# RWKV recurrence, per-chunk preparation: chunk-end decay factors for the state update derived from already scaled keys, with small elementwise work moved to GpSimd

A Trainium2 kernel in Tile, reviewed for correctness before it was run.

## The reference

~~~python
import math
import jax
import jax.numpy as jnp
from jax import lax
import numpy as np
D_MODEL = 1024
BATCH = 1
SEQ = 512
DEPTH = 2
HEAD_DIM = 64
GRID_W = 64
N_MEM = 256
A_HEADS = 8
A_WIDTH = A_HEADS * HEAD_DIM
A_GROUPS = ((128, 1), (512, 4), (2048, 16))
BAND_BLOCK = 64
B_HEADS = 8
B_WIDTH = B_HEADS * HEAD_DIM
B_DECAY_LORA = 64
B_ICLR_LORA = 64
B_GN_EPS = 64e-5
B_MIX_COLS = 3 * B_WIDTH + 2 * B_DECAY_LORA + 2 * B_ICLR_LORA
C_HEADS = 8
C_KV_HEADS = 2
C_REP = C_HEADS // C_KV_HEADS
C_WIDTH = C_HEADS * HEAD_DIM
C_KV_WIDTH = C_KV_HEADS * HEAD_DIM
ROPE_THETA = 10000.0
D_HEADS = 4
D_VDIM = 2 * HEAD_DIM
D_QK_WIDTH = D_HEADS * 2 * HEAD_DIM
D_V_WIDTH = D_HEADS * D_VDIM
M_HEADS = 4
M_WIDTH = M_HEADS * HEAD_DIM
NUM_BUCKETS = 32
REL_MAX_DISTANCE = 1024
QBLK = 128
N_BRANCHES = 5
A_SPLIT = (A_WIDTH, A_WIDTH, A_WIDTH, A_WIDTH)
B_SPLIT = (B_WIDTH, B_WIDTH, B_WIDTH, 2 * B_DECAY_LORA, 2 * B_ICLR_LORA, B_WIDTH)
C_SPLIT = (C_WIDTH, C_KV_WIDTH, C_KV_WIDTH, C_WIDTH)
D_SPLIT = (D_QK_WIDTH, D_QK_WIDTH, D_V_WIDTH, D_V_WIDTH)
M_SPLIT = (M_WIDTH, M_WIDTH)
BRANCH_WIDTHS = (A_WIDTH, B_WIDTH, C_WIDTH, D_V_WIDTH, M_WIDTH)
F32 = jnp.float32
NEG_INF = -1e30
kernel_name = 'hybrid_gated_parallel_encoder'
def split_last(t, sizes):
    parts, start = [], 0
    for size in sizes:
        parts.append(t[..., start:start + size])
        start += size
    return parts
def to_heads(t, n_heads):
    b, s, _ = t.shape
    return t.reshape(b, s, n_heads, -1).transpose(0, 2, 1, 3)
def from_heads(t):
    b, h, s, d = t.shape
    return t.transpose(0, 2, 1, 3).reshape(b, s, h * d)
def layer_norm(t, g, b, eps=1e-5):
    tf = t.astype(F32)
    mu = jnp.mean(tf, -1, keepdims=True)
    var = jnp.mean(jnp.square(tf - mu), -1, keepdims=True)
    return ((tf - mu) * lax.rsqrt(var + eps) * g + b).astype(t.dtype)
def rms_norm(t, g, eps=1e-6):
    tf = t.astype(F32)
    return (tf * lax.rsqrt(jnp.mean(jnp.square(tf), -1, keepdims=True) + eps) * g).astype(t.dtype)
def rel_bucket(rel):
    nb = NUM_BUCKETS // 2
    max_exact = nb // 2
    n = jnp.abs(rel)
    nf = jnp.maximum(n, 1).astype(F32)
    large = max_exact + (jnp.log(nf / max_exact) / math.log(REL_MAX_DISTANCE / max_exact)
                         * (nb - max_exact)).astype(jnp.int32)
    large = jnp.minimum(large, nb - 1)
    return jnp.where(rel > 0, nb, 0) + jnp.where(n < max_exact, n, large)
def dilated_branch(q, k, v, table, window, dil):
    b, h, s, d = q.shape
    radius = window // (2 * dil)
    L = s // dil
    nblk = -(-L // BAND_BLOCK)
    lp = nblk * BAND_BLOCK
    kw = BAND_BLOCK + 2 * radius
    def strided(t):
        return t.reshape(b, h, L, dil, d).swapaxes(2, 3)
    qs = jnp.pad(strided(q), ((0, 0), (0, 0), (0, 0), (0, lp - L), (0, 0)))
    kpad = ((0, 0), (0, 0), (0, 0), (radius, radius + lp - L), (0, 0))
    ks = jnp.pad(strided(k), kpad)
    vs = jnp.pad(strided(v), kpad)
    qb = qs.reshape(b, h, dil, nblk, BAND_BLOCK, d)
    idx = (jnp.arange(nblk) * BAND_BLOCK)[:, None] + jnp.arange(kw)[None, :]
    kb = ks[:, :, :, idx]
    vb = vs[:, :, :, idx]
    off = jnp.arange(kw)[None, :] - radius - jnp.arange(BAND_BLOCK)[:, None]
    bias = jnp.moveaxis(table[rel_bucket(off * dil)], -1, 0).astype(F32)
    kpos = idx - radius
    valid = (jnp.abs(off) <= radius)[None] & ((kpos >= 0) & (kpos < L))[:, None, :]
    logits = jnp.einsum('bhrnqd,bhrnkd->bhrnqk', qb, kb).astype(F32) * (d ** -0.5) + bias[:, None, None]
    logits = jnp.where(valid, logits, NEG_INF)
    m = jnp.max(logits, -1, keepdims=True)
    e = jnp.exp(logits - m)
    den = jnp.sum(e, -1, keepdims=True)
    o = jnp.einsum('bhrnqk,bhrnkd->bhrnqd', e, vb.astype(F32)) / den
    lse = (m + jnp.log(den))[..., 0]
    o = o.reshape(b, h, dil, lp, d)[:, :, :, :L].swapaxes(2, 3).reshape(b, h, s, d)
    lse = lse.reshape(b, h, dil, lp)[..., :L].swapaxes(2, 3).reshape(b, h, s)
    return o, lse
def mixer_dilated(pa, table_a):
    q, k, v, g = split_last(pa, A_SPLIT)
    q, k, v = (to_heads(t, A_HEADS) for t in (q, k, v))
    outs, lses = [], []
    for window, dil in A_GROUPS:
        o, lse = dilated_branch(q, k, v, table_a, window, dil)
        outs.append(o)
        lses.append(lse)
    wts = jax.nn.softmax(jnp.stack(lses), axis=0)
    o = jnp.sum(wts[..., None] * jnp.stack(outs), axis=0)
    return from_heads(o).astype(pa.dtype) * jax.nn.silu(g)
def rwkv7_step(state, inp):
    r, w, k, v, a, bb = inp
    sa = jnp.einsum('bhij,bhj->bhi', state, a)
    state = state * w[:, :, None, :] + sa[..., None] * bb[:, :, None, :] + v[..., None] * k[:, :, None, :]
    return state, jnp.einsum('bhij,bhj->bhi', state, r)
def mixer_rwkv(pb, mu, w0, w_up, a0, a_up, k_k, k_a, r_k, ln_g, ln_b):
    b, s, _ = pb.shape
    xm, g = pb[..., :B_MIX_COLS], pb[..., B_MIX_COLS:]
    prev = jnp.pad(xm[:, :-1], ((0, 0), (1, 0), (0, 0)))
    nxt = jnp.pad(xm[:, 1:], ((0, 0), (0, 1), (0, 0)))
    xm = xm + mu[0] * (prev - xm) + mu[1] * (nxt - xm)
    r, k, v, wd, ad = (t.astype(F32) for t in split_last(xm, B_SPLIT[:5]))
    wd = wd.reshape(b, s, 2, B_DECAY_LORA)
    ad = ad.reshape(b, s, 2, B_ICLR_LORA)
    w_log = -jax.nn.softplus(-(w0 + jnp.einsum('bser,erc->bsec', jnp.tanh(wd), w_up))) - 0.5
    decay = jnp.exp(-jnp.exp(w_log.astype(F32)))
    a = jax.nn.sigmoid((a0 + jnp.einsum('bser,erc->bsec', ad, a_up)).astype(F32))
    kk = (k * k_k).reshape(b, s, B_HEADS, HEAD_DIM)
    kk = (kk / jnp.maximum(jnp.linalg.norm(kk, axis=-1, keepdims=True), 1e-12)).reshape(b, s, B_WIDTH)
    def seq_heads(t):
        return t.reshape(b, s, B_HEADS, HEAD_DIM).transpose(1, 0, 2, 3)
    rh, vh, ah = seq_heads(r), seq_heads(v), seq_heads(-kk)
    ys, bonuses = [], []
    for e, rev in ((0, False), (1, True)):
        ke = k * (1.0 + (a[:, :, e] - 1.0) * k_a)
        be = kk * a[:, :, e]
        xs = (rh, seq_heads(decay[:, :, e]), seq_heads(ke), vh, ah, seq_heads(be))
        _, ye = lax.scan(rwkv7_step, jnp.zeros((b, B_HEADS, HEAD_DIM, HEAD_DIM), F32), xs, reverse=rev)
        ys.append(ye)
        bonuses.append(jnp.sum((r * ke * r_k.reshape(-1)).reshape(b, s, B_HEADS, HEAD_DIM), -1, keepdims=True))
    y = (ys[0] + ys[1]).transpose(1, 0, 2, 3)
    mu_y = jnp.mean(y, -1, keepdims=True)
    var_y = jnp.mean(jnp.square(y - mu_y), -1, keepdims=True)
    gn = ((y - mu_y) * lax.rsqrt(var_y + B_GN_EPS)).reshape(b, s, B_WIDTH) * ln_g + ln_b
    bonus = ((bonuses[0] + bonuses[1]) * v.reshape(b, s, B_HEADS, HEAD_DIM)).reshape(b, s, B_WIDTH)
    return (gn + bonus).astype(pb.dtype) * jax.nn.silu(g)
def axial_rope(t, row, col):
    d = t.shape[-1]
    half = d // 2
    qtr = half // 2
    freqs = ROPE_THETA ** (-(jnp.arange(qtr, dtype=F32) / qtr))
    def rot(u, pos):
        ang = pos.astype(F32)[:, None] * freqs[None, :]
        c, sn = jnp.cos(ang), jnp.sin(ang)
        u1, u2 = u[..., :qtr], u[..., qtr:]
        return jnp.concatenate([u1 * c - u2 * sn, u1 * sn + u2 * c], -1)
    tf = t.astype(F32)
    return jnp.concatenate([rot(tf[..., :half], row), rot(tf[..., half:], col)], -1).astype(t.dtype)
def mixer_axial_gqa(pc, qn_g, kn_g, row, col):
    b, s, _ = pc.shape
    q, k, v, g = split_last(pc, C_SPLIT)
    q = axial_rope(rms_norm(q.reshape(b, s, C_HEADS, HEAD_DIM), qn_g).transpose(0, 2, 1, 3), row, col)
    k = axial_rope(rms_norm(k.reshape(b, s, C_KV_HEADS, HEAD_DIM), kn_g).transpose(0, 2, 1, 3), row, col)
    v = to_heads(v, C_KV_HEADS)
    q = q.reshape(b, C_KV_HEADS, C_REP, s, HEAD_DIM)
    scale = HEAD_DIM ** -0.5
    def block(i):
        qb = lax.dynamic_slice_in_dim(q, i * QBLK, QBLK, axis=3)
        p = jax.nn.softmax(jnp.einsum('bgrqd,bgkd->bgrqk', qb, k).astype(F32) * scale, axis=-1)
        return jnp.einsum('bgrqk,bgkd->bgrqd', p, v.astype(F32))
    o = lax.map(block, jnp.arange(s // QBLK))
    o = jnp.moveaxis(o, 0, 3).reshape(b, C_HEADS, s, HEAD_DIM)
    return from_heads(o).astype(pc.dtype) * jax.nn.silu(g)
def mixer_diff(pd, lam_params, subln_g, table_d, layer_idx):
    b, s, _ = pd.shape
    q, k, v, g = split_last(pd, D_SPLIT)
    q = q.reshape(b, s, D_HEADS, 2, HEAD_DIM).transpose(3, 0, 2, 1, 4)
    k = k.reshape(b, s, D_HEADS, 2, HEAD_DIM).transpose(3, 0, 2, 1, 4)
    v = to_heads(v, D_HEADS).astype(F32)
    lam_init = 0.8 - 0.6 * math.exp(-0.3 * layer_idx)
    lq1, lk1, lq2, lk2 = lam_params[0], lam_params[1], lam_params[2], lam_params[3]
    lam = (jnp.exp(jnp.sum(lq1 * lk1)) - jnp.exp(jnp.sum(lq2 * lk2)) + lam_init).astype(F32)
    scale = HEAD_DIM ** -0.5
    kpos = jnp.arange(s)
    def block(i):
        start = i * QBLK
        qb = lax.dynamic_slice_in_dim(q, start, QBLK, axis=3)
        rel = kpos[None, :] - (start + jnp.arange(QBLK))[:, None]
        bias = jnp.moveaxis(table_d[rel_bucket(rel)], -1, 0).astype(F32)
        p = jax.nn.softmax(jnp.einsum('cbhqd,cbhkd->cbhqk', qb, k).astype(F32) * scale + bias, axis=-1)
        return jnp.einsum('bhqk,bhkd->bhqd', p[0] - lam * p[1], v)
    o = lax.map(block, jnp.arange(s // QBLK))
    o = jnp.moveaxis(o, 0, 2).reshape(b, D_HEADS, s, D_VDIM)
    o = rms_norm(o, subln_g, eps=1e-5) * (1.0 - lam_init)
    return from_heads(o).astype(pd.dtype) * jax.nn.silu(g)
def mixer_memory(pm, mem, w_mem_kv):
    q, g = split_last(pm, M_SPLIT)
    q = to_heads(q, M_HEADS)
    km, vm = split_last(jnp.einsum('bmd,dc->bmc', mem, w_mem_kv), (M_WIDTH, M_WIDTH))
    km, vm = to_heads(km, M_HEADS), to_heads(vm, M_HEADS)
    p = jax.nn.softmax(jnp.einsum('bhqd,bhmd->bhqm', q, km).astype(F32) * (HEAD_DIM ** -0.5), axis=-1)
    o = jnp.einsum('bhqm,bhmd->bhqd', p, vm.astype(F32))
    return from_heads(o).astype(pm.dtype) * jax.nn.silu(g)
def gated_merge(h, branch_outs, w_branch, w_gate, b_gate):
    d = h.shape[-1]
    terms, start = [], 0
    for i, (o, wdt) in enumerate(zip(branch_outs, BRANCH_WIDTHS)):
        proj = jnp.einsum('bsc,cd->bsd', o, w_branch[start:start + wdt])
        gate = jax.nn.sigmoid(jnp.einsum('bsd,de->bse', h, w_gate[:, i * d:(i + 1) * d]) + b_gate[i * d:(i + 1) * d])
        terms.append(gate * proj)
        start += wdt
    return sum(terms[1:], terms[0])
def setup_inputs(seed: int = 0) -> dict:
    key = jax.random.key(seed)
    ks = jax.random.split(key, 28)
    d = D_MODEL
    in_cols = sum(A_SPLIT) + sum(B_SPLIT) + sum(C_SPLIT) + sum(D_SPLIT) + sum(M_SPLIT)
    beta = (8 * DEPTH) ** -0.25
    def nrm(k, shape, scale):
        return scale * jax.random.normal(k, shape, F32)
    w_branch = jnp.concatenate(
        [nrm(jax.random.fold_in(ks[21], i), (DEPTH, wdt, d), beta * wdt ** -0.5)
         for i, wdt in enumerate(BRANCH_WIDTHS)], axis=1)
    return {
        'x': nrm(ks[0], (BATCH, SEQ, d), 1.0),
        'mem': nrm(ks[1], (BATCH, N_MEM, d), 1.0),
        'ln_in_g': 1.0 + nrm(ks[2], (d,), 0.02),
        'ln_in_b': nrm(ks[3], (d,), 0.02),
        'rel_bias': nrm(ks[4], (NUM_BUCKETS, A_HEADS + D_HEADS), 0.5),
        'w_in': nrm(ks[5], (DEPTH, d, in_cols), d ** -0.5),
        'shift_mu': jax.random.uniform(ks[6], (DEPTH, 2, B_MIX_COLS), F32, 0.0, 0.5),
        'rwkv_w0': jax.random.uniform(ks[7], (DEPTH, 2, B_WIDTH), F32, -6.5, -1.0),
        'rwkv_w_up': nrm(ks[8], (DEPTH, 2, B_DECAY_LORA, B_WIDTH), 0.1),
        'rwkv_a0': nrm(ks[9], (DEPTH, 2, B_WIDTH), 0.1),
        'rwkv_a_up': nrm(ks[10], (DEPTH, 2, B_ICLR_LORA, B_WIDTH), 0.5 * B_ICLR_LORA ** -0.5),
        'rwkv_k_k': 0.85 + nrm(ks[11], (DEPTH, B_WIDTH), 0.05),
        'rwkv_k_a': 1.0 + nrm(ks[12], (DEPTH, B_WIDTH), 0.05),
        'rwkv_r_k': nrm(ks[13], (DEPTH, B_HEADS, HEAD_DIM), 0.1),
        'rwkv_ln_g': 1.0 + nrm(ks[14], (DEPTH, B_WIDTH), 0.02),
        'rwkv_ln_b': nrm(ks[15], (DEPTH, B_WIDTH), 0.02),
        'c_qnorm_g': 1.0 + nrm(ks[16], (DEPTH, HEAD_DIM), 0.02),
        'c_knorm_g': 1.0 + nrm(ks[17], (DEPTH, HEAD_DIM), 0.02),
        'd_lambda': nrm(ks[18], (DEPTH, 4, HEAD_DIM), 0.1),
        'd_subln_g': 1.0 + nrm(ks[19], (DEPTH, D_VDIM), 0.02),
        'w_mem_kv': nrm(ks[20], (DEPTH, d, 2 * M_WIDTH), d ** -0.5),
        'w_branch': w_branch,
        'w_gate': nrm(ks[22], (DEPTH, d, N_BRANCHES * d), d ** -0.5),
        'b_gate': nrm(ks[23], (DEPTH, N_BRANCHES * d), 0.1),
        'w_out': nrm(ks[24], (DEPTH, d, d), beta * d ** -0.5),
        'ln_g': 1.0 + nrm(ks[25], (DEPTH, d), 0.02),
        'ln_b': nrm(ks[26], (DEPTH, d), 0.02),
    }
def reference(x, mem, ln_in_g, ln_in_b, rel_bias, w_in, shift_mu, rwkv_w0, rwkv_w_up, rwkv_a0,
              rwkv_a_up, rwkv_k_k, rwkv_k_a, rwkv_r_k, rwkv_ln_g, rwkv_ln_b, c_qnorm_g, c_knorm_g,
              d_lambda, d_subln_g, w_mem_kv, w_branch, w_gate, b_gate, w_out, ln_g, ln_b):
    s = x.shape[1]
    rows = s // GRID_W
    row = jnp.repeat(jnp.arange(rows, dtype=jnp.int32), GRID_W)
    col = jnp.tile(jnp.arange(GRID_W, dtype=jnp.int32), rows)
    table_a = rel_bias[:, :A_HEADS]
    table_d = rel_bias[:, A_HEADS:]
    alpha = (2 * DEPTH) ** 0.25
    mixer_sizes = (sum(A_SPLIT), sum(B_SPLIT), sum(C_SPLIT), sum(D_SPLIT), sum(M_SPLIT))
    h = layer_norm(x, ln_in_g, ln_in_b)
    for l in range(DEPTH):
        p = jnp.einsum('bsd,dc->bsc', h, w_in[l])
        pa, pb, pc, pd, pm = split_last(p, mixer_sizes)
        o_a = mixer_dilated(pa, table_a)
        o_b = mixer_rwkv(pb, shift_mu[l], rwkv_w0[l], rwkv_w_up[l], rwkv_a0[l], rwkv_a_up[l],
                         rwkv_k_k[l], rwkv_k_a[l], rwkv_r_k[l], rwkv_ln_g[l], rwkv_ln_b[l])
        o_c = mixer_axial_gqa(pc, c_qnorm_g[l], c_knorm_g[l], row, col)
        o_d = mixer_diff(pd, d_lambda[l], d_subln_g[l], table_d, l)
        o_m = mixer_memory(pm, mem, w_mem_kv[l])
        y = gated_merge(h, (o_a, o_b, o_c, o_d, o_m), w_branch[l], w_gate[l], b_gate[l])
        out = jnp.einsum('bsd,de->bse', y, w_out[l])
        h = layer_norm(alpha * h + out, ln_g[l], ln_b[l])
    return h
_drawn_inputs = setup_inputs
def setup_inputs(seed=0):
    import zlib
    import numpy as np
    out = dict(_drawn_inputs(seed))
    spreads = {}
    factors = {'mem': 7.062,
     'ln_in_g': 2.744,
     'rel_bias': 3.467,
     'rwkv_w_up': 8.0,
     'rwkv_a0': 8.0,
     'rwkv_a_up': 4.469,
     'rwkv_k_k': 39.746,
     'rwkv_k_a': 8.0,
     'rwkv_r_k': 2.696,
     'rwkv_ln_g': 45.315,
     'rwkv_ln_b': 50.796,
     'c_qnorm_g': 34.001,
     'c_knorm_g': 28.616,
     'd_lambda': 4.527,
     'd_subln_g': 56.456,
     'w_mem_kv': 6.877,
     'b_gate': 8.0}
    for name, (base, spread) in spreads.items():
        noise = np.random.default_rng([zlib.crc32(name.encode()), seed]).standard_normal(out[name].shape)
        drawn = base * np.exp(spread * noise) if base else spread * noise
        out[name] = jnp.asarray(drawn.astype(out[name].dtype))
    for name, factor in factors.items():
        out[name] = (out[name] * factor).astype(out[name].dtype)
    return out
~~~

## The kernel before

This version passed the check below.

Parts that the change does not touch are left out, as marked.

~~~python
from contextlib import ExitStack
import numpy as np
import concourse.bass as bass
import concourse.tile as tile
from concourse import mybir
from concourse._compat import with_exitstack
F32 = mybir.dt.float32
F32R = mybir.dt.float32r
BF16 = mybir.dt.bfloat16
I32 = mybir.dt.int32
AF = mybir.ActivationFunctionType
ALU = mybir.AluOpType
PSUM = bass.MemoryType.PSUM
AX = mybir.AxisListType
L = 2
S = 512
DM = 1024
DVE, ACT = "vector", "scalar"
ALPHA = (2 * L) ** 0.25
CDEC = float(np.exp(-0.5))
_CW = {}
_off = 0
# ... lines 23 to 25 left out
NCST = _off
_CW["ones"], _CW["perm"] = (_off, 128), (_off + 128, 128)
_MW = {}
# ... lines 29 to 32 left out
NMSK = _off
_PW = {}
# ... lines 35 to 39 left out
NPAR = _off
@with_exitstack
def encoder_kernel(ctx: ExitStack, tc: tile.TileContext, x, mem, ln_in, rel_bias, w_in, par, w_up, a_up,
                   d_lambda, w_mem, w_branch, w_gate, w_out, lnp, cst, cossin, onehot, cnt, msk, out):
    nc = tc.nc
    const = ctx.enter_context(tc.tile_pool(name="const", bufs=1))
    big = ctx.enter_context(tc.tile_pool(name="big", bufs=1))
    wp = ctx.enter_context(tc.tile_pool(name="wp", bufs=1))
    pp = ctx.enter_context(tc.tile_pool(name="pp", bufs=1, space=PSUM))
    def ps_g():
        return pp.tile([128, 512], F32, name="pg", tag="pg", bufs=2)
    def ps_f():
        return pp.tile([128, 512], F32, name="pf", tag="pf", bufs=1)
    def ps_s():
        return pp.tile([128, 512], F32, name="psc", tag="psc", bufs=2)
    def ps_t():
        return pp.tile([128, 512], F32, name="pt", tag="pt", bufs=2)
    def ps_o():
        return pp.tile([128, 512], F32, name="po", tag="pm", bufs=1)
    def ps_m():
        return pp.tile([128, 512], F32, name="pm", tag="pm", bufs=1)
# ... lines 61 to 70 left out
    cs_t = const.tile([128, NCST], F32, name="cst")
# ... lines 72 to 79 left out
    eps_t = const.tile([128, 2], F32, name="eps")
    nc.vector.memset(eps_t[:, 0:1], 1e-5)
    nc.vector.memset(eps_t[:, 1:2], 64e-5)
    msk_t = const.tile([128, NMSK], BF16, name="msk")
    EPS5, EPSG = eps_t[:, 0:1], eps_t[:, 1:2]
    scr_h = nc.dram_tensor("scr_h", [S, DM], F32, kind="Internal").ap()
    scr_tab = nc.dram_tensor("scr_tab", [12, 1024], F32, kind="Internal").ap()
    scr_toe = nc.dram_tensor("scr_toe", [12, 128, 1024], F32, kind="Internal").ap()
    scr_kv = nc.dram_tensor("scr_kv", [L, 4, 128, 256], F32, kind="Internal").ap()
    scr_o = nc.dram_tensor("scr_o", [18, 128, 2, S], F32, kind="Internal").ap()
    def load_w(src, n, ch):
        r = []
        for o in range(0, n, 512):
            w = min(512, n - o)
            raw = wp.tile([128, 512], F32, name="wraw" + ch, tag="wraw" + ch, bufs=2)[:, :w]
# ... lines 95 to 97 left out
    def split_w(src, n, ch="r", raws=None):
        r = []
        for raw, w in raws or load_w(src, n, ch):
            hi = wp.tile([128, 512], F32R, name="whi" + ch, tag="whi" + ch, bufs=2)[:, :w]
            lo = wp.tile([128, 512], F32R, name="wlo" + ch, tag="wlo" + ch, bufs=2)[:, :w]
# ... lines 103 to 119 left out
    def new_hT():
        return big.tile([128, 2, 8, S], F32R, name="hT", tag="hT", bufs=1)
# ... lines 122 to 124 left out
    def proj_halves(pss, l, blks, hT, chs, ws):
        ws = ws or [split_w(w_in[l, b], 1024, ch) for b, ch in zip(blks, chs)]
        for sl in (slice(0, 256), slice(256, 512)):
            for ps, w in zip(pss, ws):
                gemm3(ps[:, sl], [(*wk(w, k), hT[:, 0, k, sl], hT[:, 1, k, sl]) for k in range(8)])
    def split2(hi, lo, src, scale=None):
        if scale is None:
            nc.scalar.copy(hi, src)
            tt(lo, src, f(hi), ALU.subtract)
        else:
            act(hi, src, AF.Copy, scale=scale)
            stt(lo, src, scale, f(hi), ALU.mult, ALU.subtract)
    def rsqrt(v):
        n = v.shape[-1]
        y = wp.tile([128, 8], F32, name="rsy", tag="rsy", bufs=2)[:, :n]
        a = wp.tile([128, 8], F32, name="rsa", tag="rsa", bufs=2)[:, :n]
        ts(y.bitcast(I32), v.bitcast(I32), -0.5, float(0x5f3759df), ALU.mult, ALU.add)
        stt(a, y, 0.375 ** 0.5, v, ALU.mult, ALU.mult)
        tt(a, a, y, ALU.mult)
        stt(a, a, 1.25 / 0.375 ** 0.5, a, ALU.subtract, ALU.mult)
        stt(y, a, 1.875, y, ALU.add, ALU.mult)
        stt(a, y, -0.5, v, ALU.mult, ALU.mult)
        tt(a, a, y, ALU.mult)
        stt(v, a, 1.5, y, ALU.add, ALU.mult)
    def inv_norm(sq, ps, sums, scale, eps, op=ALU.add):
        mm(ps, sums, sq, start=True, stop=True)
        if op == ALU.max:
            ts(sq, ps, eps, None, ALU.max)
            act(sq, sq, AF.Ln)
        else:
            act(sq, ps, AF.Ln, scale=scale, bias=eps)
        act(sq, sq, AF.Exp, scale=-0.5)
        return sq
    def inv_norm_tok(sq, scale, eps):
# ... lines 159 to 161 left out
        v = wp.tile([128, 8], F32, name="rsv", tag="rsv", bufs=2)
        ts(v, ps[:, :8], scale, eps, ALU.mult, ALU.add)
        rsqrt(v)
        nc.scalar.copy(sq.rearrange("p (b c) -> p b c", c=64), v.rearrange("p (b o) -> p b o", o=1).to_broadcast([128, 8, 64]))
        ps = ps_s()
        for b in range(4):
            nc.tensor.transpose(ps[:, b * 128:(b + 1) * 128], sq[:, b * 128:(b + 1) * 128], ident)
        return ps
    def layernorm(pool, xts, gb, hT, dst):
        n = len(xts)
        mv = pool.tile([128, 4, 2], F32, name="lnmv", tag="lnmv", bufs=2)
        for j, (xt, t) in enumerate(xts):
            st = pool.tile([128, 2, 6], F32, name="lnst", tag="lnst", bufs=2)
            for i in range(2):
                nc.vector.bn_stats(out=st[:, i, :], in_=xt[:, i * 512:(i + 1) * 512])
            nc.vector.bn_aggr(out=mv[:, j], in_=st)
        ts(mv[:, :n, 1], mv[:, :n, 1], 1e-5, None, ALU.add)
        rsqrt(mv[:, :n, 1])
        for j, (xt, t) in enumerate(xts):
            for sn in (slice(0, DM),) if hT is not None else (slice(0, 512), slice(512, DM)):
                stt(xt[:, sn], xt[:, sn], mv[:, j, 0:1], gb[:, 0, sn], ALU.subtract, ALU.mult)
                stt(xt[:, sn], xt[:, sn], mv[:, j, 1:2], gb[:, 1, sn], ALU.mult, ALU.add)
                nc.sync.dma_start(out=dst[t * 128:(t + 1) * 128, sn], in_=xt[:, sn])
            if hT is None:
                continue
            for j2 in range(2):
                ps = ps_t()
                for i in range(4):
                    nc.tensor.transpose(ps[:, i * 128:(i + 1) * 128],
                                        xt[:, (4 * j2 + i) * 128:(4 * j2 + i + 1) * 128], ident)
                sl = slice(t * 128, (t + 1) * 128)
                pv = ps.rearrange("p (k t) -> p k t", k=4)
                split2(hT[:, 0, 4 * j2:4 * j2 + 4, sl], hT[:, 1, 4 * j2:4 * j2 + 4, sl], pv)
    def load_gb(pool, src):
        gb = pool.tile([128, 2, DM], F32, name="lngb", tag="lngb", bufs=1)
# ... lines 197 to 199 left out
    mT = [big.tile([128, 2, 2, 256], F32R, name="mT", tag="o", bufs=4) for _ in range(4)]
    def memory_kv(l, b):
# ... lines 202 to 204 left out
        kv = wp.tile([128, S], F32, name="kv", tag="gt", bufs=1)[:, :256]
# ... lines 206 to 209 left out
    with tc.tile_pool(name="init", bufs=1) as ip:
        mts, xts = [], []
        def load_x(t):
            xt = ip.tile([128, DM], F32, name="xt", tag="xt", bufs=4)
# ... lines 214 to 221 left out
        for t in range(2):
            mt = ip.tile([128, DM], F32, name="mt", tag="mt", bufs=2)
# ... lines 224 to 228 left out
        for t in range(2):
            for j in range(2):
                ps = ps_s()
                for i in range(4):
                    nc.tensor.transpose(ps[:, i * 128:(i + 1) * 128],
                                        mts[t][:, (4 * j + i) * 128:(4 * j + i + 1) * 128], ident)
                sl = slice(t * 128, (t + 1) * 128)
                for i in range(2):
                    m = mT[2 * j + i]
                    split2(m[:, 0, :, sl], m[:, 1, :, sl], ps[:, 256 * i:256 * i + 256].rearrange("p (k t) -> p k t", k=2))
        rb = ip.tile([32, 12], F32, name="rb", tag="rb")
        nc.sync.dma_start(out=rb, in_=rel_bias)
        oh = ip.tile([32, 1024], F32, name="oh", tag="oh")
        nc.sync.dma_start(out=oh, in_=onehot)
        ct = ip.tile([12, 1024], F32, name="ct", tag="ct")
        nc.sync.dma_start(out=ct, in_=cnt)
        tab = ip.tile([12, 1024], F32, name="tab", tag="tab")
        for i in range(2):
            ps = ps_m()
            sl = slice(i * 512, (i + 1) * 512)
            mm(ps[0:12, :], rb, oh[:, sl], start=True, stop=True)
            stt(tab[:, sl], ps[0:12, :], -1.0, ct[:, sl], ALU.mult, ALU.subtract)
        nc.sync.dma_start(out=scr_tab, in_=tab)
        for h in range(2):
            toeplitz(h)
        mk = ip.tile([128, NMSK], F32, name="mk", tag="mk")
        nc.sync.dma_start(out=mk, in_=msk)
        nc.gpsimd.tensor_copy(msk_t, mk)
    nc.sync.dma_start(out=cs_t[:, 128:], in_=cst[:, 128:NCST])
    for l in range(L):
        par_t = const.tile([128, NPAR], F32, name="par", tag="par", bufs=1)
# ... lines 260 to 263 left out
        hb = const.tile([128, 40], F32, name="hb", tag="hb", bufs=2)
# ... lines 265 to 268 left out
        def new_o():
            return big.tile([128, 2, S], F32R, name="o", tag="o", bufs=4)
        def finish_o(pool, of, out=False):
            t = pool.tile([128, 2, S], F32R, name="os", tag="os", bufs=2) if out else new_o()
            split2(t[:, 0, :], t[:, 1, :], of)
            return t
        def silu2(pool, l, blk, bufs=2, tag="g2", ch="r"):
            ps = ps_g()
            proj(ps, l, blk, hT, ch)
            g2 = pool.tile([128, S], F32, name="g2", tag=tag, bufs=bufs)
            act(g2, ps, AF.Tanh, scale=0.5)
            stt(g2, g2, 1.0, ps, ALU.add, ALU.mult)
            return g2
# ... lines 282 to 284 left out
        def reload(br, n):
            r = []
            for i in range(n):
                t = new_o()
                nc.gpsimd.dma_start(out=t, in_=scr_o[K0[br] + i])
                r.append(t)
            return r
        def branch_steps(br, os, nk, done=None, ch="f", pool=wp, gb=1, order=None):
# ... lines 293 to 295 left out
            for db in range(8):
# ... lines 297 to 299 left out
                gt = pool.tile([128, S], F32, name="gt", tag="gt", bufs=gb)
                i = br * 8 + db
                act(gt, ps, AF.Tanh, scale=0.5, bias=hb[:, i:i + 1])
                ps = ps_f() if ch == "f" else ps_g()
                w = split_w(w_branch[l, db, :, k0 * 128:(k0 + nk) * 128], nk * 128, ch)
                yield from gemm3_steps(ps, [(*wk(w, k), o[:, 0, :], o[:, 1, :]) for k, o in zip(order or range(nk), os)])
                if y[db] is None:
                    y[db] = big.tile([128, S], F32, name="y", tag="y", bufs=8)
# ... lines 308 to 326 left out
        with tc.tile_pool(name=f"att{l}", bufs=1) as at:
            def tile_of(n, shape, dt, bufs):
                return at.tile(shape, dt, name=n, tag=n, bufs=bufs)
            def halves(i):
                return slice(64 * i, 64 * i + 64), slice(64 - 64 * i, 128 - 64 * i)
            def q_stack(src):
                t = tile_of("q", [128, 2, S], F32R, 2)
                for i in range(2):
                    own, oth = halves(i)
                    act(t[own, i, :], src[own, :], AF.Copy, scale=-0.125)
                    stt(t[oth, i, :], src[own, :], -0.125, f(t[own, i, :]), ALU.mult, ALU.subtract)
                return t
            def k_stack(src, n=S):
                kh = tile_of("kh", [128, 2, S], F32R, 2)
                kl = tile_of("kl", [128, 2, S], F32R, 2)
                for i in range(2):
                    own, oth = halves(i)
                    nc.scalar.copy(kh[own, i, :n], src[own, :])
                    nc.gpsimd.dma_start(out=kh[oth, i, :n], in_=kh[own, i, :n])
                    tt(kl[own, i, :n], src[own, :], f(kh[own, i, :n]), ALU.subtract)
                    nc.gpsimd.dma_start(out=kl[oth, i, :n], in_=kl[own, i, :n])
                return kh, kl
            def score(ps, q, k, i, qb, nk, g=None):
                sl = slice(qb * 128, (qb + 1) * 128)
                for j, part in enumerate(k):
                    mm(ps[:, :nk], q[:, i, sl], part[:, i if g is None else g, :nk], start=(j == 0), stop=(j == 1))
            def softmax(ps, nk, bias=None, norm=DVE):
                st = tile_of("sst", [128, 4], F32, 16)
                p = tile_of("p", [128, S], F32, 8)[:, :nk]
                if bias is not None:
                    nc.vector.tensor_tensor_reduce(out=p, in0=ps[:, :nk], in1=bias, scale=1.0, scalar=3.0e38,
                                                   op0=ALU.add, op1=ALU.min, accum_out=st[:, 0:1])
                    src = p
                else:
                    nc.vector.tensor_reduce(out=st[:, 0:1], in_=ps[:, :nk], axis=AX.X, op=ALU.min)
                    src = ps[:, :nk]
                act(p, src, AF.Exp, scale=-1.0, bias=st[:, 0:1], accum_out=st[:, 1:2])
                nc.vector.reciprocal(st[:, 2:3], st[:, 1:2])
                if norm == DVE:
                    ts(p, p, st[:, 2:3], None, ALU.mult)
                elif norm == ACT:
                    act(p, p, AF.Copy, scale=st[:, 2:3])
                return p, st
            def transposed(p4, kb, dst):
# ... lines 371 to 380 left out
            def pv_head(of, p4, nkb, vwin, i):
# ... lines 382 to 388 left out
                lo = tile_of("olo", [128, S], F32, 1)
                act(lo[own], po[oth], AF.Copy, scale=0.5)
                stt(of[own], po[own], 0.5, lo[own], ALU.mult, ALU.add)
            def gated(of, g2, out=False):
# ... lines 393 to 457 left out
            def rotated(blk, gain):
# ... lines 459 to 462 left out
                sq = tile_of("of", [128, S], F32, 2)
                act(sq, ps, AF.Square)
                ss = inv_norm_tok(sq, 1.0 / 64, 1e-6)
                stt(t, t, gain, ss, ALU.mult, ALU.mult)
# ... lines 467 to 476 left out
            for g in range(2):
# ... lines 478 to 480 left out
                nc.scalar.copy(kh[oth, g, :], src)
                tt(kl[own, g, :], src, f(kh[own, g, :]), ALU.subtract)
                tt(kl[oth, g, :], src, f(kh[own, g, :]), ALU.subtract)
            ps = ps_g()
            proj(ps, l, 39, hT)
# ... lines 486 to 515 left out
            with tc.tile_pool(name=f"attd{l}", bufs=1) as ad:
                lt = ad.tile([128, 4, 64], F32, name="lt", tag="lt")
                nc.sync.dma_start(out=lt, in_=bass.AP(d_lambda.tensor, d_lambda[l].offset, [[0, 128], [64, 4], [1, 64]]))
                lam = ad.tile([128, 4], F32, name="lam", tag="lam")
                lp = ad.tile([128, 2, 64], F32, name="lp", tag="lp")
                tt(lp, lt[:, 0::2, :], lt[:, 1::2, :], ALU.mult)
                nc.vector.tensor_reduce(out=lam[:, 0:2], in_=lp, axis=AX.X, op=ALU.add)
                act(lam[:, 0:2], lam[:, 0:2], AF.Exp)
                lam_init = 0.8 - 0.6 * float(np.exp(-0.3 * l))
                tt(lam[:, 2:3], lam[:, 1:2], lam[:, 0:1], ALU.subtract)
                ts(lam[:, 2:3], lam[:, 2:3], -lam_init, None, ALU.add)
                ts(lam[:, 3:4], P("sub"), 0.5 * (1.0 - lam_init), None, ALU.mult)
                for h in range(4):
# ... lines 529 to 553 left out
                    o = ad.tile([128, S], F32, name="oraw", tag="oraw", bufs=2)
                    nc.scalar.copy(o, po)
                    sq = tile_of("of", [128, S], F32, 2)
                    act(sq, po, AF.Square)
                    ssd = inv_norm(sq, ps_s(), c2_t[:, :128], 1.0 / 128, EPS5)
                    stt(o, o, lam[:, 3:4], ssd, ALU.mult, ALU.mult)
# ... lines 560 to 582 left out
        with tc.tile_pool(name=f"rw{l}", bufs=1) as rp:
            def T(n, shape, bufs=1, dt=F32):
                return rp.tile(shape, dt, name=n, tag=n, bufs=bufs)
            def tmp(n="tmp"):
                return rp.tile([128, S], F32, name=n, tag="tmp", bufs=6)
            def recurrence():
# ... lines 589 to 596 left out
                WD = T("WD", [128, 8, 128])
                nc.gpsimd.memset(WD, 0.0)
                ST = [T("ST%d" % i, [128, 128]) for i in range(2)]
                for t in ST:
                    nc.gpsimd.memset(t, 0.0)
                def mixed(blk, dst):
                    ps = ps_g()
                    proj(ps, l, 16 + blk, hT)
                    act(dst, ps, AF.Copy, scale=cf[:, blk:blk + 1])
                    stt(dst[:, 1:], ps[:, :S - 1], P("mu0", blk), dst[:, 1:], ALU.mult, ALU.add)
                    stt(dst[:, :S - 1], ps[:, 1:], P("mu1", blk), dst[:, :S - 1], ALU.mult, ALU.add)
                lowr = T("lowr", [128, 2, 2, S], dt=F32R)
                for b in range(2):
                    t = tmp()
                    mixed(12 + b, t)
                    if b == 0:
                        act(t, t, AF.Tanh)
                    for e in range(2):
                        own, oth = slice(64 * e, 64 * e + 64), slice(64 - 64 * e, 128 - 64 * e)
                        nc.scalar.copy(lowr[own, e, b, :], t[own, :])
                        tt(lowr[oth, e, b, :], t[own, :], f(lowr[own, e, b, :]), ALU.subtract)
                ones_bd = C("bones")
                def project(p, res):
                    raw = tmp()
                    raw = raw.rearrange("p (e b c) -> p e b c", e=2, b=2)
                    for b, w in enumerate((w_up, a_up)):
# ... lines 623 to 627 left out
                    nc.scalar.copy(hi, raw)
                    tt(lo, raw, f(hi), ALU.subtract)
                    res.append((hi, lo))
                    for nm, b in (("k", 4), ("r", 0), ("v", 8)):
# ... lines 632 to 635 left out
                def pair_start(p):
                    res = []
                    yield from project(p, res)
                    up, k, r, v = res
                    sq = tmp()
                    act(sq, k, AF.Square, scale=P("kk", p))
                    rn = inv_norm(sq, ps_s(), ones_bd, 1.0, 1e-24, ALU.max)
                    nkk = T("nkk", [128, S], 1)
                    stt(nkk, k, cf[:, 30 + p:31 + p], rn, ALU.mult, ALU.mult)
                    vs = tmp()
                    vv = v.rearrange("p (c u t) -> p c u t", u=2, t=64)
                    vsv = vs.rearrange("p (c u t) -> p c u t", u=2, t=64)
# ... lines 648 to 659 left out
                def early(p, e):
                    if e == 0:
                        yield from pair_start(p)
                    q = pairs[p]
                    up, k, r, v, nkk, vsw, kes = (q[n] for n in ("up", "k", "r", "v", "nkk", "vsw", "kes"))
                    i = e * 4 + p
                    ps = ps_s()
                    lora(ps, up, e, 0)
                    s2 = tmp()
                    act(s2, ps, AF.Tanh, scale=0.5, bias=cf[:, 14 + i:15 + i])
                    ts(s2, s2, 1.0, None, ALU.add)
                    ps = ps_s()
                    lora(ps, up, e, 1)
                    ai = tmp()
                    act(ai, ps, AF.Tanh, scale=0.5, bias=cf[:, 22 + i:23 + i])
                    yield
                    hc = 0.5 * CDEC
                    csum = tmp()
                    nc.vector.tensor_tensor_scan(csum, M("rst"), s2, 0.0, ALU.mult, ALU.add)
                    tot = csum.rearrange("p (c t) -> p c t", t=64)[:, :, 63:64]
                    gc = T("gc", [128, 8], 2)
                    act(gc, tot.rearrange("p c o -> p (c o)"), AF.Exp, scale=-hc)
                    bef = tmp()
                    tt(bef, csum, s2, ALU.subtract)
                    aft = tmp()
                    tt(aft.rearrange("p (c t) -> p c t", t=64), tot.to_broadcast([128, 8, 64]),
                       csum.rearrange("p (c t) -> p c t", t=64), ALU.subtract)
                    if e == 0:
                        incl, excl, comp = csum, bef, aft
                    else:
                        tt(s2, aft, s2, ALU.add)
                        incl, excl, comp = s2, aft, bef
                    yield
                    ke = tmp()
                    ts(ke, ai, cf[:, 38 + p:39 + p], cf[:, 34 + p:35 + p], ALU.mult, ALU.add)
                    tt(ke, ke, k, ALU.mult)
                    ts(ai, ai, -0.5, -0.5, ALU.mult, ALU.add)
                    tt(ai, ai, nkk, ALU.mult)
                    yield
                    BK = T("BK", [128, 4, 2, 2, 64], 1)
                    A0 = T("AR", [128, 8, 3, 64], 2)
                    def cu(t):
                        return t.rearrange("p (c u t) -> p c u t", u=2, t=64)
                    gx = tmp()
                    act(gx, incl, AF.Exp, scale=hc)
                    bv = BK.rearrange("p c u s t -> p c (u s) t")
                    tt(bv[:, :, 0::3, :], cu(ai), cu(gx), ALU.mult)
                    tt(bv[:, :, 1:3, :], cu(ke), cu(gx), ALU.mult)
                    A = excl
                    act(A, excl, AF.Exp, scale=-hc)
                    tt(A, nkk, A, ALU.mult)
                    nc.scalar.copy(A0[:, :, 2, :], A.rearrange("p (c t) -> p c t", t=64))
                    yield
                    gi = incl
                    act(gi, incl, AF.Exp, scale=-hc)
                    for h in range(2):
                        sl = slice(64 * h, 64 * h + 64)
                        tt(A0[sl, :, 1 - h, :], gi[sl].rearrange("p (c t) -> p c t", t=64),
                           r[sl].rearrange("p (c t) -> p c t", t=64), ALU.mult)
                    yield
                    Z = T("Z", [128, 2, 4, 128], 2)
                    OM = T("OM", [128, 2, 8, 128], 2)
                    NS = T("NS", [128, 8, 2, 32], 2)
                    mr = M("mr%d" % e).rearrange("p (o t) -> p o t", o=1).to_broadcast([128, 4, 64])
                    mmk = M("mm%d" % e).rearrange("p (o u t) -> p o u t", o=1, u=2).to_broadcast([128, 2, 2, 64])
                    for c2 in range(2):
                        pss = [ps_s(), ps_m()]
                        MB = T("MB", [128, 2, 2, 128], 1)
                        for j in range(4):
                            c = 4 * c2 + j
                            for h, ps in enumerate(pss):
                                sl = slice(64 * h, 64 * h + 64)
                                kb_ = BK[sl, c // 2, c % 2].rearrange("p s t -> p (s t)")
                                mm(ps[:, j * 128:(j + 1) * 128], kb_, A0[sl, c, 1 - h::1 + h, :], start=True, stop=True)
                        for h, ps in enumerate(pss):
                            pv4 = ps.rearrange("p (j x t) -> p j x t", x=2, t=64)
                            k0 = 4 * h + 2 * c2
                            pn = ps.rearrange("p (c u x t) -> p c u x t", c=2, u=2, t=64)[:, :, :, 1, :]
                            for g in range(4):
                                rw = slice(32 * g, 32 * g + 32)
                                if g % 2 == e:
                                    nc.scalar.copy(NS[rw, k0:k0 + 2].rearrange("p k s t -> p k (s t)"), pn[rw, :, g // 2, :])
                                else:
                                    o = 32 * (1 - e)
                                    nc.scalar.copy(NS[rw, k0:k0 + 2, e, :], pn[rw, :, g // 2, o:o + 32])
                            tt(MB[:, h].rearrange("p c (u t) -> p c u t", u=2), pn, mmk, ALU.mult)
                            toff = 64 * (1 - h)
                            tt(OM[:, h, 4 * c2:4 * c2 + 4, toff:toff + 64], pv4[:, :, 0, :], mr, ALU.mult)
                            yield
                        pmv = ps_m()
                        for h in range(2):
                            for c in range(2):
                                j = 2 * h + c
                                mm_cols(pmv[:, j * 64:(j + 1) * 64], MB[:, h, c, :], vsw[:, 2 * c2 + c, 64 * h:64 * h + 64])
                        nc.scalar.copy(Z[:, :, 2 * c2:2 * c2 + 2, 64:128],
                                       pmv[:, 0:256].rearrange("p (h c j) -> p h c j", h=2, j=64))
                    q[e] = (Z, NS, OM, A0)
                    yield
                    act(comp, comp, AF.Exp, scale=-hc)
                    B2, K2 = ai, gx
                    tt(B2, ai, comp, ALU.mult)
                    for u in range(2):
                        tt(cu(K2)[:, :, u, :], cu(ke)[:, :, 1 - u, :], cu(comp)[:, :, 1 - u, :], ALU.mult)
                    pt = ps_s()
                    for c in range(4):
                        nc.tensor.transpose(pt[:, c * 128:(c + 1) * 128], A[:, c * 128:(c + 1) * 128], ident)
                    nc.scalar.copy(Z[:, :, :, 0:64], pt.rearrange("p (c h j) -> p h c j", h=2, j=64))
                    yield
                    for src, sw in ((B2, 0), (K2, 1)):
                        pt = ps_s()
                        for c in range(4):
                            nc.tensor.transpose(pt[:, c * 128:(c + 1) * 128], src[:, c * 128:(c + 1) * 128], ident)
                        for u in range(2):
                            rw = slice(64 * (u ^ sw), 64 * (u ^ sw) + 64)
                            for h in range(2):
                                dst = OM[rw, h].rearrange("p (c u) x -> p c u x", u=2)[:, :, u, 64 * h:64 * h + 64]
                                nc.scalar.copy(dst, pt.rearrange("p (c h j) -> p c h j", h=2, j=64)[rw, :, h, :])
                        yield
                    for h in range(2):
                        sl = slice(64 * h, 64 * h + 64)
                        idb = ident[sl, 64 * h:64 * h + 64].rearrange("p (o t) -> p o t", o=1).to_broadcast([64, 8, 64])
                        gcb = gc[sl].rearrange("p (c o) -> p c o", o=1).to_broadcast([64, 8, 64])
                        tt(A0[sl, :, h, :], idb, gcb, ALU.mult)
                    if e == 0:
                        nc.vector.tensor_copy(kes, ke)
                    else:
                        tt(kes, kes, ke, ALU.add)
                        stt(kes, kes, P("rk", p), r, ALU.mult, ALU.mult)
                        ps = ps_s()
                        mm(ps, ones_bd, kes, start=True, stop=True)
                        tt(kes, ps, v, ALU.mult)
                        q["bo"] = kes
                    yield
                def late(p, e):
                    q = pairs[p]
                    Z, NS, OM, A0 = q[e]
                    vsw = q["vsw"]
                    U = T("U", [128, 32, 32], 1)
                    nd = NS[:, :, e, :]
                    nc.vector.transpose(out=U, in_=bass.AP(nd.tensor, nd.offset, [list(nd.ap[0]), [1, 32], [64, 8], [0, 4]]))
                    W = T("W", [128, 8, 32], 1)
                    nc.scalar.copy(W, M("wid").rearrange("p (a b) -> p a b", b=32))
                    for s in range(31, 0, -1) if e == 0 else range(31):
                        if e == 0:
                            t8, rsl, n = slice(s // 4, 8), slice(0, s), s
                        else:
                            t8, rsl, n = slice(0, s // 4 + 1), slice(s + 1, 32), 31 - s
                        nt = t8.stop - t8.start
                        pr = T("pr", [128, 80], 1)[:, :nt * n].rearrange("p (a b) -> p a b", b=n)
                        tt(pr, W[:, t8, s:s + 1].to_broadcast([128, nt, n]),
                           U[:, s:s + 1, rsl].to_broadcast([128, nt, n]), ALU.mult)
                        tt(W[:, t8, rsl], W[:, t8, rsl], pr, ALU.add)
                        if s % 4 == 2:
                            yield
                    for g in range(4):
                        gs = slice(32 * g, 32 * g + 32)
                        nc.vector.transpose(out=WD[gs, :, gs].rearrange("p k (a b) -> p a k b", b=4), in_=W[gs])
                    TN, RB = U[:, 0:8, :], U[:, 8:16, :]
                    sg = [slice(32 * g, 32 * g + 32) for g in (e, 2 + e)]
                    tg = [slice(32 * g, 32 * g + 32) for g in (1 - e, 3 - e)]
                    for u in range(2):
                        nc.vector.memset(WD[tg[u], :, sg[u]], 0.0)
                        nc.vector.transpose(out=TN[sg[u]], in_=WD[sg[u], :, sg[u]])
                    ps = ps_t()
                    for k in range(8):
                        for u in range(2):
                            mm(ps[tg[u], 32 * k:32 * k + 32], NS[sg[u], k, 1 - e, :], TN[sg[u], k, :], start=True, stop=True)
                    for u in range(2):
                        nc.scalar.copy(RB[tg[u]], ps[tg[u], 0:256].rearrange("p (k s) -> p k s", s=32))
                    yield
                    ps = ps_t()
                    for k in range(8):
                        for u in range(2):
                            mm(ps[sg[u], 32 * k:32 * k + 32], RB[tg[u], k, :], WD[tg[u], k, tg[u]], start=True, stop=True)
                    for u in range(2):
                        nc.scalar.copy(WD[sg[u], :, tg[u]], ps[sg[u], 0:256].rearrange("p (k s) -> p k s", s=32))
                    yield
                    if e == 0:
                        q["sy"] = T("SY", [128, 8, 64], 2)
                    SY = q["sy"]
                    n = 0
                    for c2 in (0, 1) if e == 0 else (1, 0):
                        WA = T("WA", [128, 2, 2, 64], 1)
                        UV = T("UV", [128, 2, 2, 2, 64], 1)
# ... lines 844 to 848 left out
                        for h in range(2):
                            for c in range(2):
                                j = 2 * h + c
                                mm(px[:, j * 128:(j + 1) * 128], WD[:, 4 * h + 2 * c2 + c, :], Z[:, h, 2 * c2 + c, :],
                                   start=True, stop=True)
                        px4 = px.rearrange("p (h c x) -> p h c x", h=2, x=128)
# ... lines 855 to 859 left out
                        PE_ = T("PE", [128, 4, 128], 1)
# ... lines 861 to 867 left out
                        for u, ps in enumerate(pss):
                            tt(PE_[:, u::2].rearrange("p c (x t) -> p c x t", x=2),
                               ps[:, 0:256].rearrange("p (c x t) -> p c x t", c=2, x=2),
                               A0[:, 4 * c2 + u:4 * c2 + 4:2, 0:2], ALU.add)
                        ps = ps_t()
                        for j in range(4):
# ... lines 874 to 879 left out
                        for j in range(4) if e == 0 else range(3, -1, -1):
# ... lines 881 to 883 left out
                            if n < 7:
                                nc.scalar.copy(ST[n % 2][0:64, 0:64], blk[0:64, 0:64])
                                nc.vector.tensor_copy(ST[n % 2][64:128, 64:128], blk[64:128, 64:128])
                            n += 1
                            yield
# ... lines 889 to 897 left out
                def finish(p):
# ... lines 899 to 911 left out
                    sq = T("ysq", [128, S])
                    act(sq, ys, AF.Square)
                    yield
                    ps = inv_norm(sq, ps_m(), ones_bd, 1.0 / 64, EPSG)
# ... lines 916 to 925 left out
                    hi = rp.tile([128, S], F32R, name="yhi", tag="ysq", bufs=1)
                    nc.scalar.copy(hi, ys)
                    nc.sync.dma_start(out=scr_o[K0[1] + p, :, 0, :], in_=f(hi))
                    lo = ys.bitcast(F32R)
                    tt(lo, ys, f(hi), ALU.subtract)
                    nc.sync.dma_start(out=scr_o[K0[1] + p, :, 1, :], in_=ys)
                    yield
# ... lines 933 to 953 left out
        with tc.tile_pool(name=f"out{l}", bufs=1) as op:
            yh, wo, z = [], [], []
            last = l == L - 1
            def load_z(t):
                zt = op.tile([128, DM], F32, name="z", tag="z", bufs=4)
                nc.sync.dma_start(out=zt, in_=scr_h[t * 128:(t + 1) * 128, :])
                z.append((zt, t))
            def done(db, yt):
                hi = big.tile([128, S], F32R, name="yh", tag="y", bufs=8)
                lo = op.tile([128, S], F32R, name="yl", tag="yl", bufs=8)
                split2(hi, lo, yt, 0.5)
                yh.append((hi, lo))
                t = op.tile([128, 2, DM], F32R, name="wo", tag="wo", bufs=8)
                for o in range(0, DM, 512):
                    raw = wp.tile([128, 512], F32, name="wrawr", tag="wrawr", bufs=2)
# ... lines 969 to 978 left out
            for t in range(4):
                sl = slice(t * 128, (t + 1) * 128)
                for n in range(2):
                    ps = ps_g()
                    sn = slice(n * 512, (n + 1) * 512)
                    gemm3(ps, [(yh[k][0][:, sl], yh[k][1][:, sl], wo[k][:, 0, sn], wo[k][:, 1, sn]) for k in range(8)])
                    stt(z[t][0][:, sn], z[t][0][:, sn], ALPHA, ps, ALU.mult, ALU.add)
                if t:
# ... lines 987 to 994 left out
def _constants():
# ... lines 996 to 1012 left out
    for e in range(2):
        strict = (s < t) if e == 0 else (s > t)
        incl = (s <= t) if e == 0 else (s >= t)
        put("mr%d" % e, np.concatenate([incl, incl], 0).astype(np.float32))
        mk = np.zeros((128, 2, 64))
        mk[64:, 0] = strict
# ... lines 1019 to 1073 left out
_INS = ["x", "mem", "ln_in", "rel_bias", "w_in", "par", "w_up", "a_up", "d_lambda", "w_mem", "w_branch", "w_gate",
        "w_out", "lnp", "cst", "cossin", "onehot", "cnt", "msk"]
def kernel(**inputs):
# ... lines 1077 to 1081 left out
    for name in _INS:
        arrays[f"in_{name}_dram"] = z[name]
        args[name] = nc.dram_tensor(f"in_{name}_dram", z[name].shape, F32, kind="ExternalInput").ap()
    o = nc.dram_tensor("out_0_dram", (S, DM), F32, kind="ExternalOutput").ap()
# ... lines 1086 to 1090 left out
~~~

## The change

The state-update operands B2 and K2 need each key scaled by the decay from its position to the end of its chunk. That factor equals exp(hc·incl) times the whole-chunk decay `gc`, and `BK` already holds the keys times exp(hc·incl). The change therefore multiplies `BK` by a broadcast of `gc`, which drops one full-width exponential, one subtraction and one temporary per direction. It also moves the diagonal `A0` fill and the `WD` zeroing from VectorE to GpSimd to relieve VectorE.

~~~diff
--- before.py
+++ after.py
@@ -678,18 +678,17 @@
                     nc.vector.tensor_tensor_scan(csum, M("rst"), s2, 0.0, ALU.mult, ALU.add)
                     tot = csum.rearrange("p (c t) -> p c t", t=64)[:, :, 63:64]
                     gc = T("gc", [128, 8], 2)
                     act(gc, tot.rearrange("p c o -> p (c o)"), AF.Exp, scale=-hc)
-                    bef = tmp()
-                    tt(bef, csum, s2, ALU.subtract)
-                    aft = tmp()
-                    tt(aft.rearrange("p (c t) -> p c t", t=64), tot.to_broadcast([128, 8, 64]),
-                       csum.rearrange("p (c t) -> p c t", t=64), ALU.subtract)
+                    excl = tmp()
                     if e == 0:
-                        incl, excl, comp = csum, bef, aft
+                        tt(excl, csum, s2, ALU.subtract)
+                        incl = csum
                     else:
-                        tt(s2, aft, s2, ALU.add)
-                        incl, excl, comp = s2, aft, bef
+                        tt(excl.rearrange("p (c t) -> p c t", t=64), tot.to_broadcast([128, 8, 64]),
+                           csum.rearrange("p (c t) -> p c t", t=64), ALU.subtract)
+                        tt(s2, excl, s2, ALU.add)
+                        incl = s2
                     yield
                     ke = tmp()
                     ts(ke, ai, cf[:, 38 + p:39 + p], cf[:, 34 + p:35 + p], ALU.mult, ALU.add)
                     tt(ke, ke, k, ALU.mult)
@@ -754,13 +753,13 @@
                         nc.scalar.copy(Z[:, :, 2 * c2:2 * c2 + 2, 64:128],
                                        pmv[:, 0:256].rearrange("p (h c j) -> p h c j", h=2, j=64))
                     q[e] = (Z, NS, OM, A0)
                     yield
-                    act(comp, comp, AF.Exp, scale=-hc)
                     B2, K2 = ai, gx
-                    tt(B2, ai, comp, ALU.mult)
+                    gcu = gc.rearrange("p (c u o) -> p c u o", u=2, o=1)
+                    tt(cu(B2), bv[:, :, 0::3, :], gcu.to_broadcast([128, 4, 2, 64]), ALU.mult)
                     for u in range(2):
-                        tt(cu(K2)[:, :, u, :], cu(ke)[:, :, 1 - u, :], cu(comp)[:, :, 1 - u, :], ALU.mult)
+                        tt(cu(K2)[:, :, u, :], bv[:, :, 2 - u, :], gcu[:, :, 1 - u, :].to_broadcast([128, 4, 64]), ALU.mult)
                     pt = ps_s()
                     for c in range(4):
                         nc.tensor.transpose(pt[:, c * 128:(c + 1) * 128], A[:, c * 128:(c + 1) * 128], ident)
                     nc.scalar.copy(Z[:, :, :, 0:64], pt.rearrange("p (c h j) -> p h c j", h=2, j=64))
@@ -778,9 +777,9 @@
                     for h in range(2):
                         sl = slice(64 * h, 64 * h + 64)
                         idb = ident[sl, 64 * h:64 * h + 64].rearrange("p (o t) -> p o t", o=1).to_broadcast([64, 8, 64])
                         gcb = gc[sl].rearrange("p (c o) -> p c o", o=1).to_broadcast([64, 8, 64])
-                        tt(A0[sl, :, h, :], idb, gcb, ALU.mult)
+                        nc.gpsimd.tensor_tensor(A0[sl, :, h, :], idb, gcb, ALU.mult)
                     if e == 0:
                         nc.vector.tensor_copy(kes, ke)
                     else:
                         tt(kes, kes, ke, ALU.add)
@@ -817,9 +816,9 @@
                     TN, RB = U[:, 0:8, :], U[:, 8:16, :]
                     sg = [slice(32 * g, 32 * g + 32) for g in (e, 2 + e)]
                     tg = [slice(32 * g, 32 * g + 32) for g in (1 - e, 3 - e)]
                     for u in range(2):
-                        nc.vector.memset(WD[tg[u], :, sg[u]], 0.0)
+                        nc.gpsimd.memset(WD[tg[u], :, sg[u]], 0.0)
                         nc.vector.transpose(out=TN[sg[u]], in_=WD[sg[u], :, sg[u]])
                     ps = ps_t()
                     for k in range(8):
                         for u in range(2):
~~~

## The check

The check is the build for the chip, then a run in the instruction-level simulator with its race detector on. The run must end, and the outputs must be finite and agree with the reference within bounds. The ways it can end:

A. it passes
B. a data race: two accesses to the same memory (SBUF, PSUM or DRAM) that nothing orders, a PSUM bank conflict among them
C. a semaphore race: a wait that different increments can meet, or an increment or clear that is not ordered with a wait and can change what the wait sees
D. deadlock or hang: instructions wait on each other for ever, whether the build finds the cycle, the simulator stops, or the run times out
E. NaN or inf turns up in an output or on the way
F. wrong values: finite, but they differ from the reference by more than the check allows
G. a read of memory that was never written or still holds another tile's data, or an access out of bounds
H. the build refuses the kernel: no space, an operand or instruction that the hardware rules do not allow, or a check of the builder such as low-precision accumulation
I. the chip stops the program with an error

## The review, before the run

**Algebra.** With e = 0, the old `comp` was tot − csum and `incl` is csum. With e = 1, `comp` was csum − s2 and `incl` is tot − csum + s2. In both cases comp = tot − incl, so exp(−hc·comp) = `gc`·`gx`. The new `excl` keeps its old meaning in both branches: csum − s2 for e = 0, tot − csum for e = 1. In the e = 1 branch, `tt(s2, excl, s2, ALU.add)` reads `excl` before `act(A, excl, ...)` overwrites it.

**Layout.** `bv` flattens (u s), so `0::3` picks (u0,s0) and (u1,s1), where ai·gx was stored. Entries 1 and 2 hold ke·gx for u = 0 and u = 1. The old K2 took half 1−u of ke; the new index 2−u = 1+(1−u) is the same half, and `gcu[:, :, 1 - u, :]` matches it. `gc` column 2c+u is the 64-column chunk that `cu` addresses. Shapes are [128,4,2,64] for B2 and [128,4,64] for each K2 half. Each operand has at most three free dims, as the earlier writes to `bv` had.

**Numerics.** s2 lies in [0,2], so a chunk total is at most 128, and hc = 0.303 gives an exponent of at most 38.8. `gx` peaks near 7e16 and `gc` bottoms near 1.4e-17, far from fp32 overflow or subnormals. Rounding the argument near 38.8 costs about 2e-6 relative, comparable to the old subtraction at magnitude 128. The two exponentials may add their errors, but in-chunk products already pair exp(hc·incl) with decays this way.

**Buffers.** `BK` has one buffer and now lives until the B2 and K2 multiplies. Those multiplies need only `BK` and `gc`, and no later `BK` is written within the same `early`. The next `early` waits on VectorE work already emitted, so no cycle appears. `gc` was already read later, at `gcb`, so its lifetime does not grow.

**The `tmp` tag (6 slots).** At `gx` the old code kept ai, incl, excl, comp, ke and gx. The new code drops comp, leaving five. No remaining temporary lives longer, so slot pressure falls.

**In-place reuse.** `B2 = ai` and `K2 = gx` are overwritten after their last readers, the `bv` writes. `gi` overwrites csum only after `gc` and `gx` have read it; tracked read-before-write dependencies order this. `bv` is not rebound between its definition and its new use.

**GpSimd `A0` fill.** `A0`, `ident` and `gc` are SBUF fp32, with both inputs on the same 64 partitions. No PSUM operand appears, which the Trainium skill's PSUM page forbids for this engine. The earlier matmul reads slots {1,2} for h = 0 and {0,2} for h = 1, so the slot filled here was not read before. `late` reads `A0[..., 0:2]` afterwards, and Tile inserts the Pool-to-VectorE wait. Slot turnover with writers on several engines already existed for this tile (ScalarE then VectorE).

**GpSimd `WD` memset.** The rectangle tg×sg was last written by the opposite direction's `nc.scalar.copy(WD[sg[u], :, tg[u]], ...)` and read by the px matmuls. Tile tracks both hazards on `WD`. The concurrent VectorE transposes write and read only diagonal blocks. The following px matmuls read whole rows and must wait for Pool. All 32-partition starts are legal, and `WD` was already zeroed from GpSimd once at setup. The memset reads nothing, so no read across Q7 cores can go stale.

**PSUM and semaphores.** No bank, accumulation group or manual semaphore changes.

**Least trusted.** The cross-engine ordering of the GpSimd writes to `A0` and `WD` deserves the least trust. These are partial writes of shared tiles, and they rely wholly on Tile's overlap tracking. Both use ordinary tile slices, so the tracking sees them. Second is the tolerance left for the product of two exponentials.

A 0.90, B 0.02, C 0.005, D 0.015, E 0.01, F 0.025, G 0.005, H 0.015, I 0.005

Forecast: A.

## The result

The version passed the check. It also gave the right result on a Trainium2 chip.

## Which parts matter

Each of these was run through the same check:

- the change without its part at lines 682 to 691 (from `bef = tmp()`) of the kernel before: passed the check
- the change without its part at lines 821 to 821 (from `nc.vector.memset(WD[tg[u], :, sg[u]], 0.0)`) of the kernel before: passed the check

## Why

**Decay identity.** The removed code used comp = tot − csum with incl = csum for e = 0. For e = 1 it used comp = csum − s2 with incl = tot − csum + s2. Both give comp = tot − incl, so exp(−hc·comp) is `gc` times `gx`. `BK` already holds the keys times `gx`, and multiplying by `gc` gives the old B2 and K2 apart from rounding. The signs hold because `gc` uses `scale=-hc` on `tot` and `gx` uses `scale=hc` on `incl`. One wrong sign could have made the key factors wrong by many orders of magnitude where the chunk total is large.

**Indices.** The flat (u s) index of `bv` is 2u + s. `bv[:, :, 0::3, :]` received `cu(ai)` times `cu(gx)`. `bv[:, :, 1:3, :]` received ke: half 0 at index 1, half 1 at index 2. K2 half u needs ke half 1 − u, which sits at `2 - u`, with the decay of chunk 1 − u at `gcu[:, :, 1 - u, :]`. Writing `1 + u` there would have taken the other half. Taking `gcu` at u would have used the neighbouring chunk's decay. Both slips give finite, wrong values.

**`excl` in the e = 1 branch.** `tt(s2, excl, s2, ALU.add)` stands before `act(A, excl, AF.Exp, scale=-hc)`, which overwrites `excl` through the alias `A`. Forming `incl` after that line would have fed it an exponential. With the old block at lines 682 to 691 put back and the new multiplies kept, the version still passes. The two blocks are therefore interchangeable under the check, and dropping the extra temporary is not needed for a pass. In that run `comp` has no later reader, so it does not hold its slot up to the multiplies; the version before held it and passed too.

**`BK` lifetime.** The B2 and K2 multiplies now read the single `BK` buffer later than its last matmul, past three `yield`s. They still stand before any later `BK` write of the same generator, and they wait on nothing that comes after them. The driver that advances the generators is left out. That no cycle over this slot arises rests on the build passing.

**`A0` fill on GpSimd.** The fill writes slot h. The earlier matmuls read `A0[sl, c, 1 - h::1 + h, :]`, which is slots {1, 2} for h = 0 and {0, 2} for h = 1. Those reads do not touch the slot being filled. `late` reads `A0[..., 0:2]` afterwards through an ordinary slice, so Tile can order it. All operands are SBUF, which GpSimd can reach. A PSUM operand would have been refused. No run isolates this part; it passed with the rest.

**`WD` memset on GpSimd.** The cleared rectangle `WD[tg[u], :, sg[u]]` is off the diagonal, while the transposes beside it touch diagonal blocks only. It clears what the opposite direction left there. The px matmuls read all rows of `WD` and must follow it. Dropping the clear would have left stale off-diagonal values in them. The run that keeps this memset on VectorE also passes, so the choice of engine does not decide the result.

**Numerics.** A chunk total is at most 64·2 = 128, so the exponent is at most about 38.8. `gx` stays below about 7e16 and `gc` above about 1.4e-17, both safe in fp32.

**Not settled.** The margin to the error bound is not shown. The new multiplies alone and the `A0` fill alone were not run. Any gain in speed is not shown.

## On a chip

A simulator pass leaves open whether the GpSimd writes really land before their readers. The reported run on a Trainium2 chip gave the right result, so this did not show as a failure in that run; its margin is not shown. That the exponential's table error is real rests on the Trainium skill's page "ScalarE: Activation LUTs".

## The review in hindsight

The forecast of A was right. The step that decided it was the reduction of both branches to comp = tot − incl, followed by the match of `2 - u` and `gcu[:, :, 1 - u, :]` with the layout of `BK`. The reading of the `WD` rectangles and `A0` slots also holds.

One real weakness lies in the numerics. The review prices only the argument rounding, and that correctly: "Rounding the argument near 38.8 costs about 2e-6 relative". The Trainium skill's "ScalarE: Activation LUTs" gives a table error for exp of at most 165 ULP measured and 187 ULP computed on the ranges it covers, up to about 2e-5, roughly ten times that estimate. The sentence "The two exponentials may add their errors" points the right way but puts no number on the larger term.

The remark that the next `early` cannot form a cycle leaned on a driver that is left out; the build confirmed it.

## What to carry to other kernels

When an exponential of a difference is replaced by a product of two exponentials already at hand, check the identity in every branch. Then bound the largest and smallest factor, and count the exponential's own table error once per factor. When a buffer gains a later reader, find its next writer in code order before trusting its single slot. When a write moves to GpSimd, check that no operand is in PSUM, that its rectangle is disjoint from whatever runs beside it, and that every later reader waits for it.
